# Ordering of the expert loops on the scalar and vector engines after the Pool engine's set-up of the slot tables

A Trainium2 kernel in raw Bass, reviewed for correctness before it was run.

## The reference

~~~python
import math
import jax, jax.numpy as jnp
from jax import lax
import numpy as np
D_MODEL = 1024
BATCH = 1
SEQ = 256
DEPTH = 2
CHUNK = 64
N_META = 16
Q_BLOCK = 128
EPS = 1e-6
ROPE_THETA = 10000.0
RET_HEADS = 4
RET_QK_DIM = 128
RET_V_DIM = 128
RET_QK_W = RET_HEADS * RET_QK_DIM
RET_WIDTH = RET_HEADS * RET_V_DIM
MLA_HEADS = 4
MLA_NOPE = 128
MLA_ROPE = 64
MLA_V = 128
MLA_Q_RANK = 256
MLA_KV_RANK = 128
MLA_WIDTH = MLA_HEADS * MLA_V
MIX_WIDTH = RET_WIDTH + MLA_WIDTH
IN_SIZES = (RET_QK_W, RET_QK_W, RET_WIDTH, RET_WIDTH, MLA_Q_RANK, MLA_KV_RANK, MLA_ROPE)
D_IN = sum(IN_SIZES)
IN_SPLITS = tuple(int(s) for s in np.cumsum(IN_SIZES)[:-1])
D_FF = 3584
N_EXPERTS = 8
TOP_K = 2
N_DENSE = (DEPTH + 1) // 2
N_MOE = DEPTH // 2
kernel_name = "hybrid_retention_mla_moe_chunk_causal"
def rms_norm(x, g):
    xf = x.astype(jnp.float32)
    y = xf * lax.rsqrt(jnp.mean(xf * xf, axis=-1, keepdims=True) + EPS)
    return (y * g.astype(jnp.float32)).astype(x.dtype)
def head_rms(t):
    tf = t.astype(jnp.float32)
    return (tf * lax.rsqrt(jnp.mean(tf * tf, axis=-1, keepdims=True) + EPS)).astype(t.dtype)
def to_heads(t, h):
    b, l, _ = t.shape
    return t.reshape(b, l, h, -1).transpose(0, 2, 1, 3)
def from_heads(t):
    b, h, l, d = t.shape
    return t.transpose(0, 2, 1, 3).reshape(b, l, h * d)
def rope(t, pos):
    d = t.shape[-1]
    inv = ROPE_THETA ** (-jnp.arange(0, d, 2, dtype=jnp.float32) / d)
    ang = pos[:, None] * inv[None, :]
    cos, sin = jnp.cos(ang), jnp.sin(ang)
    tf = t.astype(jnp.float32)
    t1, t2 = tf[..., : d // 2], tf[..., d // 2:]
    out = jnp.concatenate([t1 * cos - t2 * sin, t1 * sin + t2 * cos], axis=-1)
    return out.astype(t.dtype)
def chunk_end(p):
    if p < N_META:
        return N_META
    return N_META + ((p - N_META) // CHUNK + 1) * CHUNK
def retention(q, k, v):
    b, h, l, dk = q.shape
    dv = v.shape[-1]
    dt = q.dtype
    pad = (-N_META) % CHUNK
    padw = ((0, 0), (0, 0), (pad, 0), (0, 0))
    q, k, v = jnp.pad(q, padw), jnp.pad(k, padw), jnp.pad(v, padw)
    lp = l + pad
    nc = lp // CHUNK
    qc = q.reshape(b, h, nc, CHUNK, dk)
    kc = k.reshape(b, h, nc, CHUNK, dk)
    vc = v.reshape(b, h, nc, CHUNK, dv)
    log_gamma = jnp.log1p(-jnp.exp2(-5.0 - jnp.arange(h, dtype=jnp.float32)))
    idx = jnp.arange(CHUNK, dtype=jnp.float32)
    dist = jnp.abs(idx[:, None] - idx[None, :])
    decay_in = jnp.exp(log_gamma[:, None, None] * dist).astype(dt)
    xi = jnp.exp(log_gamma[:, None] * (idx + 1.0)).astype(dt)
    zeta = jnp.exp(log_gamma[:, None] * (CHUNK - 1.0 - idx)).astype(dt)
    g_chunk = jnp.exp(log_gamma * CHUNK).astype(dt)
    scores = jnp.einsum('bhncd,bhnsd->bhncs', qc, kc) * decay_in[None, :, None]
    y_intra = jnp.einsum('bhncs,bhnse->bhnce', scores, vc)
    kv_chunk = jnp.einsum('bhnsd,bhnse->bhnde', kc * zeta[None, :, None, :, None], vc)
    def step(state, kv):
        return g_chunk[None, :, None, None] * state + kv, state
    s0 = jnp.zeros((b, h, dk, dv), dt)
    _, s_prev = lax.scan(step, s0, jnp.moveaxis(kv_chunk, 2, 0))
    y_inter = jnp.einsum('bhncd,nbhde->bhnce', qc, s_prev) * xi[None, :, None, :, None]
    y = (y_intra + y_inter).reshape(b, h, lp, dv)
    return y[:, :, pad:]
def latent_attention(c_q, c_kv, k_rope, q_norm, w_uq, kv_norm, w_ukv, pos, chunk_ids):
    l = c_q.shape[1]
    q = to_heads(rms_norm(c_q, q_norm) @ w_uq, MLA_HEADS)
    q_nope, q_pe = q[..., :MLA_NOPE], rope(q[..., MLA_NOPE:], pos)
    kv = to_heads(rms_norm(c_kv, kv_norm) @ w_ukv, MLA_HEADS)
    k_nope, v = kv[..., :MLA_NOPE], kv[..., MLA_NOPE:]
    k_pe = rope(k_rope, pos)
    scale = (MLA_NOPE + MLA_ROPE) ** -0.5
    outs = []
    for q0 in range(0, l, Q_BLOCK):
        q1 = min(q0 + Q_BLOCK, l)
        kend = min(chunk_end(q1 - 1), l)
        s = (jnp.einsum('bhqd,bhkd->bhqk', q_nope[:, :, q0:q1], k_nope[:, :, :kend])
             + jnp.einsum('bhqd,bkd->bhqk', q_pe[:, :, q0:q1], k_pe[:, :kend])) * scale
        mask = chunk_ids[q0:q1, None] >= chunk_ids[None, :kend]
        s = jnp.where(mask, s.astype(jnp.float32), -jnp.inf)
        p = jax.nn.softmax(s, axis=-1).astype(v.dtype)
        outs.append(jnp.einsum('bhqk,bhkd->bhqd', p, v[:, :, :kend]))
    return jnp.concatenate(outs, axis=2)
def swiglu(h, w_gate, w_up, w_down):
    return (jax.nn.silu(h @ w_gate) * (h @ w_up)) @ w_down
def moe_swiglu(h, router_w, w_gate, w_up, w_down):
    logits = (h @ router_w).astype(jnp.float32)
    top_val, top_idx = lax.top_k(logits, TOP_K)
    gates = jax.nn.softmax(top_val, axis=-1)
    gate_dense = jnp.sum(jax.nn.one_hot(top_idx, N_EXPERTS, dtype=jnp.float32) * gates[..., None], axis=-2)
    gate_dense = gate_dense.astype(h.dtype)
    out = jnp.zeros_like(h)
    for e in range(N_EXPERTS):
        out = out + gate_dense[..., e:e + 1] * swiglu(h, w_gate[e], w_up[e], w_down[e])
    return out
def setup_inputs(seed: int = 0) -> dict:
    key = jax.random.key(seed)
    ks = jax.random.split(key, 24)
    f32 = jnp.float32
    def nrm(k, shape, fan_in):
        return jax.random.normal(k, shape, f32) * (fan_in ** -0.5)
    def gain(k, shape):
        return 1.0 + 0.02 * jax.random.normal(k, shape, f32)
    return {
        "x": jax.random.normal(ks[0], (BATCH, SEQ, D_MODEL), f32),
        "meta_tokens": jax.random.normal(ks[1], (N_META, D_MODEL), f32),
        "attn_norm": gain(ks[2], (DEPTH, D_MODEL)),
        "w_in": nrm(ks[3], (DEPTH, D_MODEL, D_IN), D_MODEL),
        "q_norm": gain(ks[4], (DEPTH, MLA_Q_RANK)),
        "w_uq": nrm(ks[5], (DEPTH, MLA_Q_RANK, MLA_HEADS * (MLA_NOPE + MLA_ROPE)), MLA_Q_RANK),
        "kv_norm": gain(ks[6], (DEPTH, MLA_KV_RANK)),
        "w_ukv": nrm(ks[7], (DEPTH, MLA_KV_RANK, MLA_HEADS * (MLA_NOPE + MLA_V)), MLA_KV_RANK),
        "ret_out_gain": gain(ks[8], (DEPTH, RET_WIDTH)),
        "mla_out_gain": gain(ks[9], (DEPTH, MLA_WIDTH)),
        "w_out": nrm(ks[10], (DEPTH, MIX_WIDTH, D_MODEL), MIX_WIDTH),
        "ffn_norm": gain(ks[11], (DEPTH, D_MODEL)),
        "dense_w_gate": nrm(ks[12], (N_DENSE, D_MODEL, D_FF), D_MODEL),
        "dense_w_up": nrm(ks[13], (N_DENSE, D_MODEL, D_FF), D_MODEL),
        "dense_w_down": nrm(ks[14], (N_DENSE, D_FF, D_MODEL), D_FF),
        "router_w": nrm(ks[15], (N_MOE, D_MODEL, N_EXPERTS), D_MODEL),
        "moe_w_gate": nrm(ks[16], (N_MOE, N_EXPERTS, D_MODEL, D_FF), D_MODEL),
        "moe_w_up": nrm(ks[17], (N_MOE, N_EXPERTS, D_MODEL, D_FF), D_MODEL),
        "moe_w_down": nrm(ks[18], (N_MOE, N_EXPERTS, D_FF, D_MODEL), D_FF),
        "final_norm": gain(ks[19], (D_MODEL,)),
    }
def reference(x, meta_tokens, attn_norm, w_in, q_norm, w_uq, kv_norm, w_ukv,
              ret_out_gain, mla_out_gain, w_out, ffn_norm, dense_w_gate, dense_w_up,
              dense_w_down, router_w, moe_w_gate, moe_w_up, moe_w_down, final_norm):
    b = x.shape[0]
    meta = jnp.broadcast_to(meta_tokens.astype(x.dtype)[None], (b, N_META, x.shape[-1]))
    h_res = jnp.concatenate([meta, x], axis=1)
    l = h_res.shape[1]
    p_int = jnp.arange(l, dtype=jnp.int32)
    pos = p_int.astype(jnp.float32)
    chunk_ids = jnp.where(p_int < N_META, 0, 1 + (p_int - N_META) // CHUNK)
    for layer in range(DEPTH):
        hn = rms_norm(h_res, attn_norm[layer])
        proj = hn @ w_in[layer]
        r_q, r_k, r_v, r_g, c_q, c_kv, k_rope = jnp.split(proj, IN_SPLITS, axis=-1)
        rq = rope(to_heads(r_q, RET_HEADS), pos) * (RET_QK_DIM ** -0.5)
        rk = rope(to_heads(r_k, RET_HEADS), pos)
        rv = to_heads(r_v, RET_HEADS)
        y_ret = from_heads(head_rms(retention(rq, rk, rv)))
        y_ret = y_ret * ret_out_gain[layer] * jax.nn.silu(r_g)
        y_mla = latent_attention(c_q, c_kv, k_rope, q_norm[layer], w_uq[layer],
                                 kv_norm[layer], w_ukv[layer], pos, chunk_ids)
        y_mla = from_heads(head_rms(y_mla)) * mla_out_gain[layer]
        mixed = jnp.concatenate([y_ret, y_mla], axis=-1) @ w_out[layer]
        h_res = h_res + mixed
        hn = rms_norm(h_res, ffn_norm[layer])
        li = layer // 2
        if layer % 2 == 0:
            ff = swiglu(hn, dense_w_gate[li], dense_w_up[li], dense_w_down[li])
        else:
            ff = moe_swiglu(hn, router_w[li], moe_w_gate[li], moe_w_up[li], moe_w_down[li])
        h_res = h_res + ff
    out = rms_norm(h_res, final_norm)
    return out[:, N_META:]
_drawn_inputs = setup_inputs
def setup_inputs(seed=0):
    import zlib
    import numpy as np
    out = dict(_drawn_inputs(seed))
    spreads = {}
    factors = {'ret_out_gain': 4.641, 'final_norm': 8.163, 'q_norm': 3.572, 'ffn_norm': 3.396}
    for name, (base, spread) in spreads.items():
        noise = np.random.default_rng([zlib.crc32(name.encode()), seed]).standard_normal(out[name].shape)
        drawn = base * np.exp(spread * noise) if base else spread * noise
        out[name] = __import__('jax').numpy.asarray(drawn.astype(out[name].dtype))
    for name, factor in factors.items():
        out[name] = (out[name] * factor).astype(out[name].dtype)
    return out
~~~

## The kernel before

This version failed with a data race:

~~~text
RaceCondition: Single-core race (core 0)
READ(slot_norm) without proper synchronization with prior op WRITE(slot_norm) which is Pool instruction #16, but this READ is only synchronized with Pool instructions through #10.
Prior Instruction I-1059 :  PL Memset out=[dt.float32@slot_norm_set:[[17, 128], [1, 1]]] mode=Const constant=1065353216  update:S[table_set]++1
Current Instruction I-7727 : ACT Activation out=[dt.float32@scratch_set+2048:[[13632, 128], [1, 512]]] in=[dt.float32@bank0_set:[[512, 128], [1, 512]], 0, dt.float32@slot_norm_set:R[Activation_tmp_7725][[17, 128], [1, 1]], 0] func=ActivationFunctionType.Silu  update:S[e_silu]++1
~~~

Parts that the change does not touch are left out, as marked.

~~~python
from contextlib import ExitStack
import numpy as np
import concourse.bass as bass
from concourse import mybir
F32 = mybir.dt.float32
F32R = mybir.dt.float32r
I32 = mybir.dt.int32
ALU = mybir.AluOpType
ACT = mybir.ActivationFunctionType
AX = mybir.AxisListType
P = 128
D = 1024
DK = D // P
META = 16
FRAMES = 256
L = META + FRAMES
CHUNK = 64
EPS = 1e-6
HEADS = 4
QR, KVR = 256, 128
ROPE = 64
SCALE = (P + ROPE) ** -0.5
DFF = 3584
EXPERTS = 8
CAP = 128
BIG = 1e30
SCRATCH = 13632
GAIN_AT = 10144
UNIT = 2048
SLOTS = 6
HSLOTS = 3
MOE_SLOTS = SLOTS + 1
AHEAD = HSLOTS
UQ_COLS, UKV_COLS = 1536, 1024
DECAY, MASK = 384, 416
T1_COLS, T2_COLS = HEADS * DECAY + MASK, HEADS * L
ATTN_UNITS = 18
CHUNKS = DFF // 256
FFN_UNITS = 3 * CHUNKS
DENSE_AT = ATTN_UNITS
ATTN1_AT = ATTN_UNITS + FFN_UNITS
MOE_AT = 2 * ATTN_UNITS + FFN_UNITS
N_UNITS = MOE_AT + EXPERTS * FFN_UNITS
MOE_CHUNKS = DFF // 512
ROUNDS = FRAMES // CAP
PASSES = ROUNDS * EXPERTS
SLOT_COLS = PASSES + 1
U_UQ, U_UKV, U_RV, U_RG, U_T1, U_RG2, U_T2, U_WO = 6, 7, 8, 10, 11, 12, 13, 14
G_ATTN, G_FFN, G_RET, G_MLA, G_Q, G_KV, G_COLS = 0, 16, 32, 40, 48, 52, 54
C_COS, C_SIN, C_COS64, C_SIN64 = 0, L, 2 * L, 3 * L
C_ID = 4 * L
C_TRI, C_IOTA = C_ID + P, C_ID + 2 * P
C_LOW = C_IOTA + CAP
C_PACK = C_LOW + EXPERTS * EXPERTS
C_ROW = C_PACK + 7 * P // 4
C_COLS = C_ROW + HEADS * P
TILES = [(META, P), (META + P, P), (0, META)]
OUTS = (["ckv", "kpe", "cq0", "cq1", "q0", "sckv", "scq", "q1", "q2", "q3", "k0", "k1", "k2", "k3",
# ... lines 59 to 61 left out
N_OUTS = len(OUTS)
PROB_TILES = [(P, 0, META + P), (P, META + P, MASK), (META, MASK, MASK + META)]
GROUPS = [(0, 4), (4, 6), (6, 7), (7, 8)]
ROPES = ["kpe", "q0", "q1", "q2", "q3", "k0", "k1", "k2", "k3", "qpe0", "qpe1"]
N_ROPES = len(ROPES)
DIRECT = (U_UQ, U_UKV, U_T1, U_T2)
# ... lines 68 to 77 left out
FFN_ORDER = ffn_order()
FFN_POS = {key: n for n, key in enumerate(FFN_ORDER)}
MOE_ORDER = moe_order()
def is_direct(n):
    return (n - (ATTN1_AT if n >= ATTN1_AT else 0)) in DIRECT
SPLIT_OF = {}
DIRECT_OF = {}
# ... lines 85 to 87 left out
MOE_SPLIT = len(SPLIT_OF)
UNIT_OF = {v: k for k, v in SPLIT_OF.items()} | {MOE_SPLIT + n: MOE_AT + n for n in range(AHEAD)}
def build(nc, stream, h0, gains, router_w, fnorm, consts, out):
    with ExitStack() as ctx:
        def sb(name, shape, dt=F32):
            return ctx.enter_context(nc.sbuf_tensor(name, shape, dt))
        def sem(name):
            return ctx.enter_context(nc.semaphore(name))
# ... lines 96 to 132 left out
        hn_rows = nc.dram_tensor("hn_rows", (FRAMES, D), F32).ap()
        acc_rows = nc.dram_tensor("acc_rows", (FRAMES + CAP, D), F32).ap()
        slot_rows = nc.dram_tensor("slot_rows", (P * SLOT_COLS, 3), I32).ap()
# ... lines 136 to 180 left out
        bank = [ctx.enter_context(nc.psum_tensor(f"bank{i}", [P, 512], F32)) for i in range(8)]
# ... lines 182 to 212 left out
        gwt_done, gwt_ready, g_ready, gt_done, xg_ready = (
            sem("gwt_done"), sem("gwt_ready"), sem("g_ready"), sem("gt_done"), sem("xg_ready"))
        table_set, table_out, slot_ready, pair_ready, slot_out, table_in = (
            sem("table_set"), sem("table_out"), sem("slot_ready"), sem("pair_ready"), sem("slot_out"), sem("table_in"))
        gates_ready, hn_out, rows_in, rows_set = sem("gates_ready"), sem("hn_out"), sem("rows_in"), sem("rows_set")
        acc_out, acc_in = sem("acc_out"), sem("acc_in")
# ... lines 219 to 316 left out
        def _(pool):
# ... lines 318 to 324 left out
            nc.gpsimd.tensor_tensor(rw_gain[:, :, :], rw_sb[:, :, :], g, ALU.mult).then_inc(rw_ready, 1)
            nc.gpsimd.iota(slot_sb[:, :, 0:1], [[0, SLOT_COLS]], base=FRAMES, channel_multiplier=1).then_inc(table_set, 1)
            nc.gpsimd.memset(slot_sb[:, :, 1:3], 0).then_inc(table_set, 1)
            for t in range(2):
                nc.gpsimd.iota(tok_pair[:, 2 * t:2 * t + 2, 0:1], [[0, 2]], base=t * P, channel_multiplier=1).then_inc(table_set, 1)
            nc.gpsimd.memset(slot_gate[:, 0:1, :], 0.0).then_inc(table_set, 1)
            nc.gpsimd.memset(slot_norm[:, 0:1, :], 1.0).then_inc(table_set, 1)
            pool.wait_ge(table_set, 6)
            slots = slot_rows.rearrange("(c n) w -> c n w", c=P)
            pool.dma_start(slots, slot_sb[:, :, :]).then_inc(table_out, 16)
# ... lines 335 to 805 left out
        def _(act):
            A = nc.scalar.activation
# ... lines 808 to 938 left out
                    elif name[0] == "b":
                        keep(name, std[:, h, :])
                    else:
                        root(name, sq3[:, 2 * (name == "sR"), :], P)
                    if name == "yM0":
                        high(b + 10)
                    elif name == "yM1":
                        high(b + 11)
                    elif name == "bM3":
                        act.wait_ge(mixf_ready, 5 * layer + 1)
                        A(mla_parts[layer][0][:, :, f0:L], qn[:, :, f0:L], ACT.Copy).then_inc(mix_hi, 1)
                    elif name == "sR":
                        high(b + 12)
                        act.wait_ge(rg_scaled, 2 * layer + 2)
                        A(rg[:, :, f0:L], rg[:, :, f0:L], ACT.Silu).then_inc(silu_g, 1)
                for h in range(HEADS):
                    act.wait_ge(mixf_ready, 5 * layer + 2 + h)
                    A(ret_parts[layer][0][:, h, f0:L], qT[:, h, f0:L], ACT.Copy).then_inc(mix_hi, 1)
            def dense():
                for m, (kind, c) in enumerate(FFN_ORDER):
                    n = SPLIT_OF[DENSE_AT] + m + HSLOTS
                    if kind == "u":
                        act.wait_ge(af_ready, c + 1)
                        A(ad_hi[c % 2], a_dense, ACT.Copy).then_inc(a_hi_ready, 1)
                    if m < FFN_UNITS - 1:
                        high(n)
                    if kind == "g":
                        act.wait_ge(g_scaled, c + 1)
                        A(sil_dense, sil_dense, ACT.Silu).then_inc(silu_done, 1)
            def turn_copies():
                def copy(n):
                    part, t = n // 2, n % 2
                    act.wait_ge(tok_done, n + 1)
                    A(acc[:, t, part * 512:(part + 1) * 512], bank[4 * part + t][:, :], ACT.Copy).then_inc(tok_free, 1)
                def square(n):
                    part, t = n // 2, n % 2
                    act.wait_ge(tok_done, n + 1)
                    A(sq[:, n * 512:(n + 1) * 512], bank[4 * part + t][:, :], ACT.Square,
                      accum_out=dev_tok[:, t, part:part + 1]).then_inc(tok_square, 1)
                copy(0)
                copy(1)
                square(0)
                square(1)
                A(warm[:, :], eps_sb[:, :], ACT.Sqrt)
                square(2)
                square(3)
                copy(2)
                act.wait_ge(tok_sum, 1)
                A(dev_tok[:, :, 2:3], dev_tok[:, :, 2:3], ACT.Sqrt, bias=eps_sb[:, 0:1], scale=1.0 / D).then_inc(tok_std, 1)
                copy(3)
            def scatter_copy(it):
                act.wait_ge(w_used, it * FFN_UNITS + MOE_SPLIT)
                act.wait_ge(acc_out, it * 16 + 16)
                A(ye[:, 0:512], bank[4][:, :], ACT.Copy, scale=slot_gate[:, it, :])
                A(ye[:, 512:1024], bank[5][:, :], ACT.Copy, scale=slot_gate[:, it, :]).then_inc(ye_ready, 1)
            def take(n):
                for j in range(2):
                    act.wait_ge(gt_done, n * 2 + j + 1)
                    A(x_hi[:, 4 * j:4 * j + 4, :], bank[7 - j][:, :].rearrange("p (a b) -> p a b", a=4), ACT.Copy).then_inc(e_xhi, 1)
            def expert(it, final=False):
                def high_of(m):
                    n = MOE_SPLIT + m
                    act.wait_ge(slot_in[m % MOE_SLOTS], it * (16 * FFN_UNITS // MOE_SLOTS) + moe_arrivals(m))
                    act.wait_ge(w_used, it * FFN_UNITS + (n - HSLOTS + 1))
                    A(w_hi[:, n % HSLOTS, :], moe_slot(m), ACT.Copy).then_inc(split_hi, 1)
                def hidden(c):
                    act.wait_ge(at_done, it * MOE_CHUNKS + c + 1)
                    A(ae_hi[c % 2], bank[6 if c < MOE_CHUNKS - 1 else 3][:, :], ACT.Copy).then_inc(e_ahi, 1)
                for m, (kind, c, i) in enumerate(MOE_ORDER):
                    if (kind, i) == ("u", 1):
                        act.wait_ge(e_gu, it * MOE_CHUNKS + c + 1)
                        A(sil_moe, bank[c % 2][:, :], ACT.Silu, scale=slot_norm[:, it, :]).then_inc(e_silu, 1)
                    last = (kind, c, i) == ("d", MOE_CHUNKS - 2, 0)
                    if last:
                        hidden(c + 1)
                    if not final or m + HSLOTS < FFN_UNITS:
                        high_of(m + HSLOTS)
                    if (kind, i) == ("g", 1) and c:
                        hidden(c - 1)
                    if last and not final:
                        take(it + 1)
                if not final:
                    scatter_copy(it + 1)
            act.wait_ge(ones_set, 4)
            A(warm[:, :], eps_sb[:, :], ACT.Sqrt)
            act.wait_ge(gains_in, 16)
            high_half(0, 0)
            for k in range(DK):
                if k == 4:
                    high_half(0, 1)
                row_high(0, k)
            high_half(1, 0)
            high_half(1, 1)
            for k in range(DK):
                row_square(k)
            high(2)
            attention(0)
            n = SPLIT_OF[DENSE_AT]
            rows(1, late=(n - 1, n), mid=(n + 1,))
            row_root(1)
            high(n + 2)
            dense()
            rows(2)
            high(SPLIT_OF[ATTN1_AT] + 2)
            attention(1)
            high(MOE_SPLIT - 1)
            high(MOE_SPLIT)
            high(MOE_SPLIT + 1)
            turn_copies()
            high(MOE_SPLIT + 2)
            take(0)
            act.wait_ge(gexp_in, 1)
            A(v12[:, :, 2:3], v12[:, :, 2:3], ACT.Exp).then_inc(gexp_out, 1)
            A(warm[:, :], eps_sb[:, :], ACT.Silu)
            act.wait_ge(rounds_ready, 1)
            last = act.value_load(rounds_sb[0:1, 1:2], min_val=EXPERTS - 1, max_val=PASSES - 1)
            with act.Fori(0, last) as it:
                expert(it)
            expert(last, final=True)
            for half in range(2):
                act.wait_ge(y_half, half + 1)
                A(y_hi[:, half * 512:(half + 1) * 512], bank[4 + half][:, :], ACT.Copy,
                  scale=slot_gate[:, last + 1, :]).then_inc(y_hi_ready, 1)
                if half == 0:
                    A(warm[:, :], eps_sb[:, :], ACT.Sqrt)
            def square(n):
                half, t = n // 2, n % 2
                c = slice(half * 512, (half + 1) * 512)
                act.wait_ge(acc_added, n + 1)
                A(res[:, t, c], acc[:, t, c], ACT.Square, scale=D ** -0.5, accum_out=fin[:, t, half:half + 1]).then_inc(fsq, 1)
            square(0)
            square(1)
            for t in range(2):
                square(2 + t)
                act.wait_ge(fsq, 3 + t)
                act.wait_ge(fin_eps, t + 1)
                A(fin[:, t, 3:4], fin[:, t, 1:2], ACT.Sqrt, bias=fin[:, t, 2:3]).then_inc(fstd, 1)
            act.wait_ge(graded_ready, 1)
            act.wait_ge(fin_scale, 2)
            A(res[:, 1, 512:D], graded, ACT.Copy, scale=fin[:, 1, 3:4]).then_inc(last_half, 1)
            act.wait_ge(last_half, 1)
            act.dma_start(out[P:2 * P, 512:D], res[:, 1, 512:D]).then_inc(out_stored, 16)
        @block.vector
        def _(dve):
            V = nc.vector
            chain = [0]
            def link(ins, inc=None):
                if inc is not None:
                    ins.then_inc(inc, 1)
                    dve.wait_ge(inc, 1)
                    return
                chain[0] += 1
                ins.then_inc(link_sem, 1)
                dve.wait_ge(link_sem, chain[0])
            def low(n):
                dve.wait_ge(split_hi, n + 1)
                V.tensor_tensor(w_lo[:, n % HSLOTS, :], slot(UNIT_OF[n]), w_hi[:, n % HSLOTS, :].bitcast(F32),
                                ALU.subtract).then_inc(split_lo, 1)
            def low_half(u, j):
                dve.wait_ge(split_hi if j else first_hi, u + 1)
                c = slice(j * UNIT // 2, (j + 1) * UNIT // 2)
                V.tensor_tensor(w_lo[:, u, c], ring[:, u, c], w_hi[:, u, c].bitcast(F32),
                                ALU.subtract).then_inc(split_lo if j else first_lo, 1)
            def row_low(n, k):
                dve.wait_ge(row_hi, n * DK + k + 1)
                high_part, low_part = row(n, k)
                V.scalar_tensor_tensor(out=low_part, in0=hT[:, k, :], scalar=row_gain(n, k), in1=high_part.bitcast(F32),
                                       op0=ALU.mult, op1=ALU.subtract).then_inc(row_ready, 1)
            def half_squares(n):
                dve.wait_ge(sq_ready, n * DK + 4)
                V.tensor_tensor(sq3[:, 2:4, :], sq3[:, 0:2, :], sq3[:, 2:4, :], ALU.add).then_inc(half_summed, 1)
            def sum_squares(n):
                dve.wait_ge(sq_ready, n * DK + DK)
                link(V.tensor_tensor(sq3[:, 6:8, :], sq3[:, 4:6, :], sq3[:, 6:8, :], ALU.add))
                dve.wait_ge(half_summed, n + 1)
                link(V.tensor_tensor(sq3[:, 2:4, :], sq3[:, 2:4, :], sq3[:, 6:8, :], ALU.add))
                V.tensor_tensor(sq3[:, 3, :], sq3[:, 2, :], sq3[:, 3, :], ALU.add).then_inc(sq_summed, 1)
            def row_scale(n):
                dve.wait_ge(std_ready, n + 1)
                link(V.reciprocal(r_row[:, :], std[:, 3, :]))
            def attention(layer):
                u0 = base_of(layer)
                b = SPLIT_OF[u0]
                f0 = META if layer else 0
                def rope(r):
                    name = ROPES[r]
                    if name == "kpe":
                        dst = kpe
                    elif name.startswith("qpe"):
                        dst = qpe[:, int(name[3]), :]
                    else:
                        dst = (qT if name[0] == "q" else kT)[:, int(name[1]), :]
                    cos, sin = (col(C_COS64, L), col(C_SIN64, L)) if "pe" in name else (cos_r[:, :], sin_r[:, :])
                    c = slice(first_of(name, layer), L)
                    dst, cos, sin = dst[:, c], cos[:, c], sin[:, c]
                    dve.wait_ge(out_free, o_(name, layer) + 1)
                    V.tensor_tensor(dst, raw[:, r % 3, c], cos, ALU.mult).then_inc(link_sem, 1)
                    chain[0] += 1
                    if layer or r:
                        dve.wait_ge(rope_done, layer * N_ROPES + r)
                    V.tensor_tensor(rot[:, c], turned[:, r % 3, c], sin, ALU.mult).then_inc(rot_ready, 1)
                    dve.wait_ge(link_sem, chain[0])
                    dve.wait_ge(rot_ready, layer * N_ROPES + r + 1)
                    if name == "kpe":
                        link(V.tensor_tensor(dst, dst, rot[:, c], ALU.add))
                        V.tensor_tensor(dst, dst, r_row[:, :], ALU.mult).then_inc(rope_done, 1)
                    else:
                        V.tensor_tensor(dst, dst, rot[:, c], ALU.add).then_inc(rope_done, 1)
                def latent_norm():
                    dve.wait_ge(mean_rooted, layer + 1)
                    link(V.reciprocal(std[:, 0:2, :], std[:, 0:2, :]))
                    for x, g, s in [(ckv, G_KV + layer, 0), (cq[:, 0, :], G_Q + 2 * layer, 1), (cq[:, 1, :], G_Q + 2 * layer + 1, 1)]:
                        V.scalar_tensor_tensor(out=x, in0=x, scalar=gain(g), in1=std[:, s, :],
                                               op0=ALU.mult, op1=ALU.mult).then_inc(c_ready, 1)
                def mask_max(h):
                    dve.wait_ge(sc_done, HEADS * layer + h + 1)
                    ps, p = bank[6 + h % 2], p_of(h)
                    mask = slot(u0 + U_T1)[:, HEADS * DECAY:HEADS * DECAY + MASK]
                    x = V.tensor_tensor(p[:, 0:MASK], ps[:, 0:MASK], mask, ALU.add)
                    if layer == 0:
                        link(x)
                        x = V.tensor_copy(p[0:META, MASK:MASK + META], ps[0:META, MASK:MASK + META])
                    x.then_inc(sc_free, 1)
                    dve.wait_ge(sc_free, HEADS * layer + h + 1)
                    for t, (rows, c0, c1) in enumerate(PROB_TILES[0:2 if layer else 3]):
                        link(V.tensor_reduce(nmx[0:rows, h, t:t + 1], p[0:rows, c0:c1], axis=AX.X, op=ALU.max))
                    V.tensor_scalar(nmx[:, h, :], nmx[:, h, :], -SCALE, None, ALU.mult).then_inc(p1_ready, 1)
                def normalise(h):
                    dve.wait_ge(exp_done, HEADS * layer + h + 1)
                    link(V.reciprocal(sums[:, h, :], sums[:, h, :]))
                    p = p_of(h)
# ... lines 1170 to 1319 left out
            def routing():
                E = EXPERTS
# ... lines 1322 to 1329 left out
                V.tensor_tensor(ca, la, lb, ALU.is_gt)
                link(V.tensor_tensor(cb, la, lb, ALU.is_equal))
                link(V.tensor_tensor(cb, cb, earlier, ALU.mult))
                link(V.tensor_tensor(ca, ca, cb, ALU.add))
                link(V.tensor_reduce(rank, ca, axis=AX.X, op=ALU.add))
                link(V.tensor_scalar(sel, rank, 2.0, None, ALU.is_lt), sel_ready)
                dve.wait_ge(tok_square, 4)
                V.tensor_tensor(dev_tok[:, :, 2:3], dev_tok[:, :, 0:1], dev_tok[:, :, 1:2], ALU.add).then_inc(tok_sum, 1)
                V.tensor_scalar(far, sel, -4096.0, 4096.0, ALU.mult, ALU.add)
                V.tensor_scalar(oh1, rank, 0.0, None, ALU.is_equal)
                link(V.tensor_scalar(oh2, rank, 1.0, None, ALU.is_equal))
                dve.wait_ge(pos_done, 1)
                for t in range(2):
                    x = V.tensor_tensor(route[:, 0:E, t], far[:, t, :], bank[2][:, t * E:(t + 1) * E], ALU.add)
                link(x)
                dve.wait_ge(tok_std, 1)
                link(V.reciprocal(dev_tok[:, :, 3:4], dev_tok[:, :, 2:3]))
                for t in range(2):
                    x = V.tensor_scalar(G[:, t, :], col(C_IOTA, CAP), route[:, 0, t:t + 1], dev_tok[:, t, 3:4],
                                        ALU.is_equal, ALU.mult)
                x.then_inc(g_ready, 1)
                dve.wait_ge(total_done, 1)
                link(V.tensor_reduce(cnt[:, 0:1], bank[3][:, 0:8], axis=AX.X, op=ALU.max))
                link(V.tensor_scalar(cnt[:, 1:2], cnt[:, 0:1], float(CAP), -float(CAP), ALU.is_gt, ALU.mult))
                link(V.tensor_scalar(nxt, route[:, EXPERTS - 1, :], cnt[:, 1:2], None, ALU.add))
                for t in range(2):
                    x = V.tensor_scalar(G_last[:, t, :], col(C_IOTA, CAP), nxt[:, t:t + 1], None, ALU.is_equal)
                x.then_inc(g_ready, 1)
                gained(1)
                V.tensor_scalar(rounds_sb[:, 1:2], cnt[:, 1:2], -EXPERTS / CAP, EXPERTS - 1.0, ALU.mult, ALU.add)
                V.tensor_scalar(rounds_sb[:, 0:1], cnt[:, 0:1], float(CAP), 1.0, ALU.is_gt, ALU.add).then_inc(rounds_ready, 1)
                dve.wait_ge(gwt_done, 1)
                V.tensor_copy(into_tokens, bank[3][:, 0:FRAMES]).then_inc(gwt_ready, 1)
                take(0)
                for i, oh in ((0, oh1), (1, oh2)):
                    link(V.tensor_tensor(gate, oh, logit, ALU.mult))
                    link(V.tensor_reduce(v12[:, :, i:i + 1], gate, axis=AX.X, op=ALU.add))
                link(V.tensor_tensor(v12[:, :, 2:3], v12[:, :, 1:2], v12[:, :, 0:1], ALU.subtract))
                V.tensor_tensor(v12[:, :, 2:3], v12[:, :, 2:3], dev_tok[:, :, 3:4], ALU.mult).then_inc(gexp_in, 1)
                low(MOE_SPLIT + 2)
                link(V.scalar_tensor_tensor(out=place, in0=route[:, 0:E, 0:2].rearrange("p e t -> p t e"), scalar=float(SLOT_COLS),
                                       in1=col(C_IOTA, E).unsqueeze(1).to_broadcast([P, 2, E]), op0=ALU.mult, op1=ALU.add))
                for i, oh in ((0, oh1), (1, oh2)):
                    link(V.tensor_tensor(placed, oh, place, ALU.mult))
                    link(V.tensor_reduce(slot_f[:, :, i:i + 1], placed, axis=AX.X, op=ALU.add))
                link(V.tensor_scalar(slot_up, slot_f, float(CAP * SLOT_COLS), float(EXPERTS - CAP * SLOT_COLS), ALU.is_ge, ALU.mult))
                V.tensor_tensor(tok_slot[:, :].rearrange("p (t i) -> p t i", t=2), slot_f, slot_up, ALU.add).then_inc(slot_ready, 1)
                dve.wait_ge(gexp_out, 1)
                link(V.tensor_scalar(v12[:, :, 3:4], v12[:, :, 2:3], 1.0, None, ALU.add))
                link(V.reciprocal(v12[:, :, 3:4], v12[:, :, 3:4]))
                link(V.tensor_tensor(v12[:, :, 2:3], v12[:, :, 2:3], v12[:, :, 3:4], ALU.mult))
                pair_gate = tok_pair[:, :, 1:2].bitcast(F32).rearrange("p (t i) n -> p t i n", t=2)
                pair_norm = tok_pair[:, :, 2:3].bitcast(F32).rearrange("p (t i) n -> p t i n", t=2)
                for i in range(2):
                    V.tensor_copy(pair_norm[:, :, i, :], dev_tok[:, :, 3:4])
                V.tensor_copy(pair_gate[:, :, 0, :], v12[:, :, 3:4])
                V.tensor_copy(pair_gate[:, :, 1, :], v12[:, :, 2:3]).then_inc(pair_ready, 1)
            def take(n):
                for j in range(2):
                    dve.wait_ge(e_xhi, n * 2 + j + 1)
                    d = slice(4 * j, 4 * j + 4)
                    V.tensor_tensor(x_lo[:, d, :], bank[7 - j][:, :].rearrange("p (a b) -> p a b", a=4),
                                    x_hi[:, d, :].bitcast(F32), ALU.subtract).then_inc(xg_ready, 1)
            def add_out(j):
                dve.wait_ge(sc_out, j + 1)
                half, t = j // 2, j % 2
                a = acc[:, t, half * 512:(half + 1) * 512]
                V.tensor_tensor(a, a, bank[j][:, :], ALU.add).then_inc(acc_added, 1)
            def expert(it, final=False):
                def low_of(m):
                    n = MOE_SPLIT + m
                    dve.wait_ge(split_hi, it * FFN_UNITS + (n + 1))
                    V.tensor_tensor(w_lo[:, n % HSLOTS, :], moe_slot(m), w_hi[:, n % HSLOTS, :].bitcast(F32),
                                    ALU.subtract).then_inc(split_lo, 1)
                def hidden(c):
                    dve.wait_ge(e_ahi, it * MOE_CHUNKS + c + 1)
                    V.tensor_tensor(ae_lo[c % 2], bank[6 if c < MOE_CHUNKS - 1 else 3][:, :], ae_hi[c % 2].bitcast(F32),
                                    ALU.subtract).then_inc(e_a, 1)
                for m, (kind, c, i) in enumerate(MOE_ORDER):
                    if (kind, i) == ("u", 1):
                        dve.wait_ge(e_silu, it * MOE_CHUNKS + c + 1)
                        V.scalar_tensor_tensor(out=a_moe, in0=bank[2 + c % 2][:, :], scalar=slot_norm[:, it, :], in1=sil_moe,
                                               op0=ALU.mult, op1=ALU.mult).then_inc(e_af, 1)
                    last = (kind, c, i) == ("d", MOE_CHUNKS - 2, 0)
                    if last:
                        hidden(c + 1)
                    if not final or m + HSLOTS < FFN_UNITS:
                        low_of(m + HSLOTS)
                    if (kind, i) == ("g", 1) and c:
                        hidden(c - 1)
                    if last and not final:
                        take(it + 1)
            link(V.memset(rot, 0.0))
            dve.wait_ge(gains_in, 16)
            low_half(0, 0)
            for k in range(DK):
                if k == 4:
                    low_half(0, 1)
                row_low(0, k)
            low_half(1, 0)
            low_half(1, 1)
            half_squares(0)
            sum_squares(0)
            low(2)
            attention(0)
            row_scale(1)
            low(SPLIT_OF[DENSE_AT] + 2)
            dense()
            low(SPLIT_OF[ATTN1_AT] + 1)
            half_squares(2)
            sum_squares(2)
            low(SPLIT_OF[ATTN1_AT] + 2)
            attention(1)
            routing()
            dve.wait_ge(rounds_ready, 1)
            last = dve.value_load(rounds_sb[0:1, 1:2], min_val=EXPERTS - 1, max_val=PASSES - 1)
            with dve.Fori(0, last) as it:
                expert(it)
            expert(last, final=True)
            def y_low(half):
                c = slice(half * 512, (half + 1) * 512)
                dve.wait_ge(y_hi_ready, half + 1)
                V.scalar_tensor_tensor(out=y_lo[:, c], in0=bank[4 + half][:, :], scalar=slot_gate[:, last + 1, :],
                                       in1=y_hi[:, c].bitcast(F32), op0=ALU.mult, op1=ALU.subtract).then_inc(y_lo_ready, 1)
            y_low(0)
            dve.wait_ge(acc_in, 16)
            dve.wait_ge(fn_in, 16)
            add_out(0)
            y_low(1)
            add_out(1)
            add_out(2)
            add_out(3)
            dve.wait_ge(fsq, 2)
            V.tensor_scalar(fin[:, :, 2:3], fin[:, :, 0:1], EPS, None, ALU.add).then_inc(fin_eps, 2)
            dve.wait_ge(acc_added, 4)
            V.tensor_tensor(graded, acc[:, 1, 512:D], fn_sb[:, 512:D], ALU.mult).then_inc(graded_ready, 1)
            for t in range(2):
                dve.wait_ge(fstd, t + 1)
                V.reciprocal(fin[:, t, 3:4], fin[:, t, 3:4]).then_inc(fin_scale, 1)
                dve.wait_ge(fin_scale, t + 1)
                c = slice(0, 512 if t else D)
                V.scalar_tensor_tensor(out=res[:, t, c], in0=acc[:, t, c], scalar=fin[:, t, 3:4], in1=fn_sb[:, c],
                                       op0=ALU.mult, op1=ALU.mult).then_inc(res_ready, 1)
def _tables():
    f = np.float32
    pos = np.arange(L, dtype=f)
    def angles(dim):
        inv = f(10000.0) ** (-np.arange(0, dim, 2, dtype=f) / f(dim))
        ang = (pos[:, None] * inv[None, :]).astype(f)
        return np.cos(ang).astype(f).T, np.sin(ang).astype(f).T
    c = np.zeros((P, C_COLS), f)
    cos, sin = angles(P)
    c[:, C_COS:C_COS + L], c[:, C_SIN:C_SIN + L] = np.tile(cos, (2, 1)), np.concatenate([-sin, sin])
    cos, sin = angles(ROPE)
    c[:, C_COS64:C_COS64 + L], c[:, C_SIN64:C_SIN64 + L] = np.tile(cos, (4, 1)), np.tile(np.concatenate([-sin, sin]), (2, 1))
    c[:, C_ID:C_ID + P] = np.eye(P)
    c[:, C_TRI:C_TRI + P] = np.triu(np.ones((P, P)), 1)
    c[:, C_IOTA:C_IOTA + CAP] = np.arange(CAP)
    c[:, C_LOW:C_PACK] = np.tril(np.ones((EXPERTS, EXPERTS)), -1).ravel()
    c[:, C_PACK + 96:C_PACK + P] = 1.0
    for h in range(HEADS):
        c[32 * h, C_ROW + h * P:C_ROW + (h + 1) * P] = 1.0
    gamma = np.log1p(-np.exp2(-5.0 - np.arange(HEADS, dtype=np.float64)))
    t1, t2 = np.zeros((P, T1_COLS), f), np.zeros((P, T2_COLS), f)
    j = np.arange(P)
    i = np.arange(2 * P)
    allowed = i[None, :] // CHUNK >= j[:, None] // CHUNK
    for h in range(HEADS):
        w = np.exp(gamma[h] * np.abs(i[None, :] - j[:, None])) * allowed * P ** -0.5
        t1[:, h * DECAY:h * DECAY + 2 * P] = w
        t1[:, h * DECAY + 2 * P:(h + 1) * DECAY] = w[:, :P]
        a = np.arange(L)
        t2[:META, h * L:(h + 1) * L] = np.exp(gamma[h] * np.abs(a[None, :] - np.arange(META)[:, None])) * P ** -0.5
    block = np.where(j[:, None] // CHUNK >= j[None, :] // CHUNK, 0.0, -BIG)
    m = t1[:, HEADS * DECAY:]
    m[:, META:META + P] = block
    m[:, META + P + META + P:] = block
    return c, t1, t2
def kernel(**inputs):
    import numpy as _np
    import concourse.bacc as _bacc
    from concourse import mybir as _mybir
    from concourse.bass_utils import run_bass_kernel_spmd as _run
    x = {k: _np.asarray(v) for k, v in inputs.items()}
    consts, t1, t2 = _tables()
    units = _np.zeros((N_UNITS, P, UNIT), _np.float32)
    def cols(w):
        return w.reshape(DK, P, 256).transpose(1, 0, 2).reshape(P, UNIT)
    for layer in range(2):
        at = 0 if layer == 0 else ATTN1_AT
        rq, rk, rv, rg, cq, ckv, kr = _np.split(x["w_in"][layer], [512, 1024, 1536, 2048, 2304, 2432], axis=1)
        units[at] = cols(_np.concatenate([ckv, kr, kr], axis=1))
        units[at + 1] = cols(cq)
        for i in range(2):
            units[at + 2 + i] = cols(rq[:, 256 * i:256 * (i + 1)])
            units[at + 4 + i] = cols(rk[:, 256 * i:256 * (i + 1)])
            units[at + U_RV + i] = cols(rv[:, 256 * i:256 * (i + 1)])
            units[at + (U_RG, U_RG2)[i]] = cols(rg[:, 256 * i:256 * (i + 1)])
        uq = x["w_uq"][layer].reshape(QR, HEADS, P + ROPE)
        uq = _np.concatenate([uq[:, :, P:].reshape(QR, HEADS * ROPE), uq[:, :, :P].reshape(QR, HEADS * P)], axis=1)
        units[at + U_UQ, :, :UQ_COLS] = uq.reshape(2, P, 768).transpose(1, 0, 2).reshape(P, UQ_COLS)
        ukv = x["w_ukv"][layer].reshape(KVR, HEADS, 2, P).transpose(0, 2, 1, 3)
        units[at + U_UKV, :, :UKV_COLS] = ukv.reshape(KVR, UKV_COLS)
        units[at + U_T1, :, :T1_COLS], units[at + U_T2, :, :T2_COLS] = t1, t2
        for i in range(4):
            units[at + U_WO + i] = cols(x["w_out"][layer][:, 256 * i:256 * (i + 1)])
    def ffn(at, gate, up, down):
        for n, (kind, c) in enumerate(FFN_ORDER):
            if kind == "d":
                units[at + n] = down[256 * c:256 * (c + 1)].reshape(2, P, D).transpose(1, 0, 2).reshape(P, UNIT)
            else:
                units[at + n] = cols((gate if kind == "g" else up)[:, 256 * c:256 * (c + 1)])
    ffn(DENSE_AT, x["dense_w_gate"][0], x["dense_w_up"][0], x["dense_w_down"][0])
    for e in range(EXPERTS):
        for n, (kind, c, i) in enumerate(MOE_ORDER):
            if kind == "d":
                w = x["moe_w_down"][0, e][512 * c + 256 * i:512 * c + 256 * (i + 1)].reshape(2, P, D)
            else:
                w = x["moe_w_gate" if kind == "g" else "moe_w_up"][0, e][512 * i:512 * (i + 1), 512 * c:512 * (c + 1)].reshape(4, P, 512)
            units[MOE_AT + e * FFN_UNITS + n] = w.transpose(1, 0, 2).reshape(P, UNIT)
    def lanes(v):
        return v.reshape(-1, P).T
    gains = _np.concatenate([lanes(x[n]) for n in ("attn_norm", "ffn_norm", "ret_out_gain", "mla_out_gain", "q_norm", "kv_norm")], axis=1)
    h0 = _np.concatenate([x["meta_tokens"], x["x"][0]], axis=0).T.reshape(DK, P, L).transpose(1, 0, 2)
    arrays = {
        "stream": units, "h0": h0, "gains": gains,
        "router_w": x["router_w"][0].reshape(DK, P, EXPERTS).transpose(1, 0, 2),
        "fnorm": _np.broadcast_to(_np.stack([x["final_norm"], x["ffn_norm"][1]]), (P, 2, D)), "consts": consts,
    }
    arrays = {k: _np.ascontiguousarray(v) for k, v in arrays.items()}
    nc = _bacc.Bacc("TRN2", target_bir_lowering=False, num_devices=1)
    args = [nc.dram_tensor(k, v.shape, _mybir.dt.float32, kind="ExternalInput").ap() for k, v in arrays.items()]
    args.append(nc.dram_tensor("out", (FRAMES, D), _mybir.dt.float32, kind="ExternalOutput").ap())
# ... lines 1563 to 1566 left out
~~~

## The change

The expert loops scale the gate and up projections by a per-slot normaliser, `slot_norm[:, it, :]`. Column 0 of it is a constant 1.0, because the first pass already carries the normalisation in its dispatch matrix `G`. The Pool engine writes that column during set-up and counts it on `table_set`. The change makes the scalar and vector engines wait for all six set-up steps, once each before their `Fori` loops, so that column 0 is finished before any pass reads it, at no cost inside the loop.

~~~diff
--- before.py
+++ after.py
@@ -1050,8 +1050,9 @@
             act.wait_ge(gexp_in, 1)
             A(v12[:, :, 2:3], v12[:, :, 2:3], ACT.Exp).then_inc(gexp_out, 1)
             A(warm[:, :], eps_sb[:, :], ACT.Silu)
             act.wait_ge(rounds_ready, 1)
+            act.wait_ge(table_set, 6)
             last = act.value_load(rounds_sb[0:1, 1:2], min_val=EXPERTS - 1, max_val=PASSES - 1)
             with act.Fori(0, last) as it:
                 expert(it)
             expert(last, final=True)
@@ -1441,8 +1442,9 @@
             low(SPLIT_OF[ATTN1_AT] + 2)
             attention(1)
             routing()
             dve.wait_ge(rounds_ready, 1)
+            dve.wait_ge(table_set, 6)
             last = dve.value_load(rounds_sb[0:1, 1:2], min_val=EXPERTS - 1, max_val=PASSES - 1)
             with dve.Fori(0, last) as it:
                 expert(it)
             expert(last, final=True)
~~~

## The check

The check is the build for the chip, then a run in the instruction-level simulator with its race detector on. The run must end, and the outputs must be finite and agree with the reference within bounds. The ways it can end:

A. it passes
B. a data race: two accesses to the same memory (SBUF, PSUM or DRAM) that nothing orders, a PSUM bank conflict among them
C. a semaphore race: a wait that different increments can meet, or an increment or clear that is not ordered with a wait and can change what the wait sees
D. deadlock or hang: instructions wait on each other for ever, whether the build finds the cycle, the simulator stops, or the run times out
E. NaN or inf turns up in an output or on the way
F. wrong values: finite, but they differ from the reference by more than the check allows
G. a read of memory that was never written or still holds another tile's data, or an access out of bounds
H. the build refuses the kernel: no space, an operand or instruction that the hardware rules do not allow, or a check of the builder such as low-precision accumulation
I. the chip stops the program with an error

## The review, before the run

**The reported conflict.** Pool writes `slot_norm[:, 0:1, :]` with the memset that is its instruction #16. ACT reads it at `it = 0` in `A(sil_moe, ..., ACT.Silu, scale=slot_norm[:, it, :])`. The detector saw ACT ordered only through Pool #10. Counting back from #16 over the five other set-up instructions, #10 is the `rw_gain` product that carries `rw_ready`.

**Counts on `table_set`.** The visible increments are the `slot_sb` iota (1), the `slot_sb` memset (2), two `tok_pair` iotas (3, 4), the `slot_gate` memset (5) and the `slot_norm` memset (6). Reaching 6 therefore needs the very write that raced. All six come from one engine, and Pool already uses the same threshold in `pool.wait_ge(table_set, 6)`. If a later compute instruction of Pool in hidden code increments it again, a `>= 6` wait still holds.

**Second reader.** DVE reads the same column in `scalar_tensor_tensor(out=a_moe, ..., scalar=slot_norm[:, it, :], ...)`. It has its own wait, and it also follows ACT through `e_silu`. The final `expert(last, final=True)` comes after both waits in program order. A wait before `Fori` covers every trip, because column 0 is not seen to be written again.

**Deadlock.** Pool's set-up instructions directly follow the `rw_gain` product, and ACT was already ordered after that product. None of the shown set-up increments waits on ACT or DVE loop work, so the new waits close no cycle.

**Semaphore race.** There is one incrementing engine, no visible clear, and the threshold equals the visible total. This is safe.

**Build.** Two ordinary waits are added before `value_load`. Shapes, operands and space do not change, and the earlier version reached simulation.

**Values.** Pass 0 multiplies `G` by `dev_tok[:, t, 3:4]`, so a norm of 1.0 is right. Later passes take `pair_norm` from the same reciprocal, and the scale goes on the silu input and on the up product. Empty slots start with norm 0 and gate 0 from `memset(slot_sb[:, :, 1:3], 0)`. The `pair_norm` copies come before the last `pair_gate` copy, which carries `pair_ready`, on the same in-order engine. `rounds_sb` gives last = 7, or 15 on overflow, so `slot_norm` column 15 fits its 17 columns and `slot_gate` column 16 fits its 18.

**Least trusted place: columns 1 and up of `slot_norm`.** They are filled after the slot table returns from DRAM, by code that is not shown. `table_set >= 6` says nothing about those writes. For `it = 1`, ACT has passed `take(1)`, which waits `gt_done` up to 4. It has also passed `scatter_copy(1)`, which waits `acc_out >= 32` and reads `slot_gate[:, 1, :]`.

If the norm columns are written beside the gate columns and share their completion signal (`gates_ready` looks like it), this chain orders them. DVE inherits the order through `e_silu`. If no increment that this chain waits for covers the norm copy, a second race on `slot_norm` appears at the second pass.

The failed run stopped at a read of column 0, so it gives no evidence for later passes. A column shift between gate (`it + 1`) and norm (`it`) would also show only there, as wrong values.

**Other reuse.** `sil_moe`, `a_moe`, `ye` and the PSUM banks keep their existing waits. The change only delays loop entry, and it does so behind work that should have finished long before.

The named fault is fully closed for both readers. The remaining risk is in the unseen fill of the later columns.

A 0.62, B 0.19, C 0.02, D 0.02, E 0.03, F 0.08, G 0.02, H 0.01, I 0.01

Forecast: A

## The result

The version passed the check.

## Why

**Column 0 of `slot_norm` on ACT.** The earlier run decides this place. It reported Pool instruction #16, the memset of constant 1065353216 (the bits of 1.0f), against an ACT Silu whose scale pointer is `slot_norm`, with ACT ordered only through Pool #10. Before the change, no wait of ACT covered that write before the loop.

The new `act.wait_ge(table_set, 6)` covers it. The printed increments are the `slot_sb` iota (1), the `slot_sb` memset (2), two `tok_pair` iotas (3, 4), the `slot_gate` memset (5) and `nc.gpsimd.memset(slot_norm[:, 0:1, :], 1.0).then_inc(table_set, 1)` (6). The threshold equals the printed total, so these increments cannot meet it without the last of them. A threshold of 5 could be met after the `slot_gate` memset and would leave the reported write unordered (not run).

**The same column on DVE.** `a_moe` is formed with `scalar=slot_norm[:, it, :]`. DVE now has its own wait. It also follows ACT's Silu through `dve.wait_ge(e_silu, it * MOE_CHUNKS + c + 1)`, and that Silu now comes after the memset. The ACT wait covers the reported read directly, and the DVE wait looks like a second cover of DVE's read. A version with only one of the two waits was not run, and the printed part does not settle whether the DVE wait alone would have ordered ACT's read through the weight splits (`split_lo`) and `e_gu`.

**Coverage of the loop.** Both waits stand ahead of `with act.Fori(0, last)` and `with dve.Fori(0, last)`, and `expert(last, final=True)` follows in program order. One wait serves every trip because the memset happens once. A wait placed after the loop would have left the first trip exposed.

**No deadlock.** In code order, the holder is Pool's set-up. Its six counted instructions come after the `rw_gain` product, with no wait among them. The waiters, ACT and DVE, come to the new lines after `rounds_ready`. Nothing in the printed set-up waits for work behind those lines, and the run ended.

**Later columns.** `last` is 7, or 15 when an expert has more than 128 tokens, so at least seven loop trips and the final pass ran. The pass shows that, in this run, the detector found no race on the columns read after column 0 and the outputs stayed within the bounds. On ACT a visible chain supports this: by its second trip it has been through `scatter_copy(1)`, which waits for `acc_out` at 32 and reads `slot_gate[:, 1, :]`. How the norm columns are tied to that chain lies in lines left out.

**Values.** Column 0 may be 1.0 because `G` already carries `dev_tok[:, t, 3:4]` for the first pass. Later passes take the same reciprocal through `pair_norm`. Omitting either would give wrong scales.

**Not settled.** Nothing printed says whether any input overflowed an expert, so trips 8 to 15 may not have run. Whether the old version would have given wrong numbers is also open, because it was stopped by the detector.

## On a chip

A simulator pass shows ordering and values, not the real timing of Pool against ACT and DVE. The "GPSIMD Engine Reference" page of the Trainium skill supports the fix on a chip: a Pool write counts as complete only when its data has landed in SBUF from all eight cores, so six increments mean that the memset is visible. No run on a chip is shown.

## The review in hindsight

The forecast was right. The deciding step was "Reaching 6 therefore needs the very write that raced", followed by finding the second reader on DVE and checking that both waits stand before every trip. Those steps match the tool report and the printed lines.

The weight left on B came from columns 1 and up, whose fill is left out above. That doubt was reasonable, and the review worked the visible chain out to `acc_out >= 32` before pricing it. One point was left half drawn: having noted that DVE follows ACT through `e_silu`, it could have said that, given the ACT wait, the DVE wait looks like a second cover of DVE's read.

## What to carry to other kernels

When a race report names a set-up write and a late reader, count every increment on the semaphore and check that the new threshold cannot be met without that write; a threshold below the total may be met by the other increments alone. List all engines that read the buffer, and place the wait before the first trip of each loop. Then check the same buffer's other writers separately, since a wait for set-up says nothing about columns filled later.
